# A change to a kernel

A Trainium2 kernel in Tile. Each change is traced through the code before it is run; then its result is given, and at the end why.

## The inputs

From the reference program:

~~~python
D_MODEL = 1024
BATCH = 1
SEQ = 256
DEPTH = 2
GRID_W = 64
CTX_LEN = 256
EPS = 1e-6
N_DIR = 2
D_CONV = D_MODEL // 4
D_MLSTM = D_MODEL // 2
D_LRU = D_MODEL // 4
D_MIX = D_CONV + D_MLSTM + D_LRU
CONV_WIDTH = 31
MLSTM_HEADS = 4
MLSTM_HD = D_MLSTM // MLSTM_HEADS
MLSTM_CHUNK = 128
LRU_HEADS = 4
LRU_BW = D_LRU // LRU_HEADS
LRU_CONV_WIDTH = 4
LRU_C = 8.0
SPLITS = (D_CONV, D_CONV, D_MLSTM, D_MLSTM, D_MLSTM, D_MLSTM,
          N_DIR * MLSTM_HEADS, N_DIR * MLSTM_HEADS, D_LRU, D_LRU)
IN_COLS = sum(SPLITS)
N_GROUPS = 4
EXPERTS_PER_GROUP = 4
N_EXPERTS = N_GROUPS * EXPERTS_PER_GROUP
TOP_K = 2
D_EXPERT = 512
kernel_name = 'hybrid_conv_mlstm_rglru_hmoe_dit'
~~~

The reference program's inputs, by name, type and shape:

~~~text
x: float32 [1, 256, 1024]
c: float32 [1, 1024]
ctx: float32 [1, 256, 1024]
c_ctx: float32 [1024]
w_mod: float32 [2, 1024, 6144]
b_mod: float32 [2, 6144]
norm1_g: float32 [2, 1024]
norm2_g: float32 [2, 1024]
w_in: float32 [2, 1024, 3088]
conv_w: float32 [2, 31, 256]
conv_b: float32 [2, 256]
conv_ln_g: float32 [2, 256]
conv_ln_b: float32 [2, 256]
mlstm_b_i: float32 [2, 2, 4]
mlstm_b_f: float32 [2, 2, 4]
mlstm_norm_g: float32 [2, 512]
lru_conv_w: float32 [2, 2, 4, 256]
lru_conv_b: float32 [2, 2, 256]
lru_w_a: float32 [2, 2, 4, 64, 64]
lru_b_a: float32 [2, 2, 256]
lru_w_x: float32 [2, 2, 4, 64, 64]
lru_b_x: float32 [2, 2, 256]
lru_lambda: float32 [2, 2, 256]
w_out: float32 [2, 1024, 1024]
w_rg: float32 [2, 1024, 4]
b_rg: float32 [2, 4]
w_re: float32 [2, 1024, 16]
b_re: float32 [2, 16]
w_gate: float32 [2, 16, 1024, 512]
w_up: float32 [2, 16, 1024, 512]
w_down: float32 [2, 16, 512, 1024]
final_g: float32 [1024]
~~~

## The kernel

This version passes the check below. Parts that the changes do not touch are left out, as marked.

~~~python
from contextlib import ExitStack
import concourse.bass as bass
import concourse.tile as tile
from concourse import mybir
from concourse._compat import with_exitstack
F32 = mybir.dt.float32
F32R = mybir.dt.float32r
I32 = mybir.dt.int32
AF = mybir.ActivationFunctionType
OP = mybir.AluOpType
AX = mybir.AxisListType
P = 128
D = 1024
KC = 8
NE = 16
EPS = 1e-6
BIG = 1e30
DH = 128
NTAP = 31
C_IDENT, C_MB0, C_MB1, C_TRI0, C_TRI1, C_STRICT, C_IOTA = [128 * i for i in range(7)]
C_MISC = 128 * 7
NCONST = C_MISC + 32
RING = 7
OVER = 6
RING2 = (1, 1)
ORDER = [4 * g + j for j in range(4) for g in (0, 2, 1, 3)]
@with_exitstack
def hybrid_kernel(ctx, tc, x, c, cx, c_ctx, w_mod, b_mod, norm1_g, norm2_g, w_in, conv_w, conv_b, conv_ln_g,
                  conv_ln_b, mlstm_b_i, mlstm_b_f, mlstm_norm_g, lru_conv_w, lru_conv_b, lru_w_a, lru_b_a,
                  lru_w_x, lru_b_x, lru_lambda, w_out, w_rg, b_rg, w_re, b_re, w_gate, w_up, w_down, final_g,
                  consts, out, dbg=None):
    nc = tc.nc
    V, S, G, T = nc.vector, nc.scalar, nc.gpsimd, nc.tensor
    keep = ctx.enter_context(tc.tile_pool(name="keep", bufs=1))
    ring = ctx.enter_context(tc.tile_pool(name="ring", bufs=RING))
    dram = ctx.enter_context(tc.tile_pool(name="dram", bufs=1, space=bass.MemoryType.DRAM))
    box = {}
    def show(name, ap):
        if dbg is not None and name in dbg:
            nc.sync.dma_start(dbg[name], ap)
    Yd = dram.tile([NE, P, D], F32, name="Yd", tag="Yd")
    cnt = [0]
    def bank(shape=(P, 512)):
        cnt[0] += 1
        return box["ps"].tile(list(shape), F32, tag="ps", name=f"ps{cnt[0]}", bufs=box["nps"])
    def kt(shape, dt=F32, name=None, tag=None, bufs=1):
        return keep.tile(list(shape), dt, name=name, tag=tag or name, bufs=bufs)
    blob = kt([P, NCONST], name="blob")
    nc.scalar.dma_start(blob[:, 0:P], consts[:, 0:P])
    ident = blob[:, C_IDENT:C_IDENT + P]
    maskb = [blob[:, C_MB0:C_MB0 + P], blob[:, C_MB1:C_MB1 + P]]
    tri = [blob[:, C_TRI0:C_TRI0 + P], blob[:, C_TRI1:C_TRI1 + P]]
# ... lines 53 to 58 left out
    def halves(a):
        return a[0].rearrange("(i p) d -> p i d", p=P)
    def hload(a, name, tag, pool=None):
        t = (pool or keep).tile([P, 2, D], F32, name=name, tag=tag, bufs=1)
        nc.sync.dma_start(t, halves(a))
        return t
    def pair(tag, name, dt=F32):
        return [kt([P, 4, 512], dt, name=f"{name}{h}", tag=f"{tag}{h}") for h in "ab"]
    ones = kt([P, P], name="ones")
    V.memset(ones, 1.0)
    def rows(a, s, **kw):
        return a.rearrange(s, **kw)
    r1 = "l (k p) -> (l k) p"
    r2 = "l d (k p) -> (l d k) p"
    groups = [
# ... lines 74 to 77 left out
        [("bm1", rows(b_mod[1], "(k p) -> k p", p=P)), ("ba", rows(lru_b_a, r2, p=P)),
         ("bx", rows(lru_b_x, r2, p=P)), ("lam", rows(lru_lambda, r2, p=P)),
         ("lcw", rows(lru_conv_w, "l d j (k p) -> (l d j k) p", p=P))],
        [("cw", rows(conv_w, "l j (k p) -> (l j k) p", p=P))],
    ]
    col = {}
    rtall = kt([P, 4, P], name="rtall", tag="uLa")
    rts = []
    for gi, grp in enumerate(groups):
        rt = rtall[:, gi]
        o = 0
        for name, ap in grp:
# ... lines 90 to 92 left out
            o += n
        rts.append((rt, o))
        if gi == 1:
            nc.scalar.dma_start(blob[:, P:], consts[:, P:])
    def columns(gi):
        rt, o = rts[gi]
        pc = kt([P, o], name=f"pc{gi}")
        ps = bank()
        T.transpose(ps[:, :o], rt[:o, :], ident[:o, :o])
        V.tensor_copy(pc, ps[:, :o])
        for name, _ in groups[gi]:
            _, o0, n = col[name]
            col[name] = pc[:, o0:o0 + n]
    cS = kt([P, KC, 32], name="cS")
    V.memset(cS, 0.0)
    cwh = kt([P, 2 * NTAP * 2], name="cwh")
# ... lines 109 to 111 left out
    def first_columns():
        columns(0)
        S.activation(cS[:, :, 0], col["c"], AF.Silu)
        S.activation(cS[:, :, 1], col["cc"], AF.Silu)
    def other_columns():
        for gi in (1, 2, 3):
            columns(gi)
        V.tensor_scalar(cwh, col["cw"], 0.5, None, op0=OP.mult)
        for name, t in halfs.items():
            V.tensor_scalar(t, col[name], 0.5, None, op0=OP.mult)
# ... lines 122 to 124 left out
        V.tensor_scalar(lt, lam, -1.0, 0.0, op0=OP.mult, op1=OP.max)
        V.scalar_tensor_tensor(lsp, lam, -1.0, lam, op0=OP.mult, op1=OP.min)
        S.activation(lsp, lsp, AF.Exp)
        S.activation(lsp, lsp, AF.Ln, bias=onec)
        V.tensor_tensor(lsp, lsp, lt, op=OP.add)
        V.tensor_scalar(scol, lsp, -4.0, None, op0=OP.mult)
        V.tensor_scalar(snh, lsp, 2.0, None, op0=OP.mult)
    bif, brt = [], []
    for l in range(2):
        t = kt([P, 16], name=f"bif{l}")
        nc.scalar.dma_start(t[:, 0:8], mlstm_b_i[l].rearrange("d h -> (d h)").partition_broadcast(P))
        nc.scalar.dma_start(t[:, 8:16], mlstm_b_f[l].rearrange("d h -> (d h)").partition_broadcast(P))
        bif.append(t)
        t = kt([P, 20], name=f"brt{l}")
        nc.scalar.dma_start(t[:, 0:4], b_rg[l].partition_broadcast(P))
        nc.scalar.dma_start(t[:, 4:20], b_re[l].partition_broadcast(P))
        brt.append(t)
    modc = [kt([P, 48, 2], name=f"modc{l}") for l in range(2)]
    s1 = [kt([P, KC, 2], name=f"s1_{l}") for l in range(2)]
    s2 = [kt([P, KC, 2], name=f"s2_{l}") for l in range(2)]
    wn = [0]
    def wtile(src, shape, pool=None):
        wn[0] += 1
        t = (pool or ring).tile(list(shape), F32, tag="w", name=f"w{wn[0]}")
        nc.sync.dma_start(t, src)
        return t
    def split(eng, hi, lo, raw):
        S.copy(hi, raw)
        eng.tensor_tensor(lo, raw, hi.bitcast(F32), op=OP.subtract)
    def wsplit(w, a):
        raw = wcols(w, a)
        wn[0] += 1
        hi, lo = [ring.tile([P, KC, 256], F32R, tag="w", name=f"w{wn[0]}{p}") for p in "hl"]
        for hf in range(2):
            sl = slice(4 * hf, 4 * hf + 4)
            split((V, G)[hf], hi[:, sl], lo[:, sl], raw[:, sl])
        return hi, lo
    def wcols(w, a, n=256):
        return wtile(w[:, a:a + n].rearrange("(k p) f -> p k f", p=P), [P, KC, n])
    def mod_mm(l, q, tmp):
        ps = bank()
        for hf in range(2):
            w = wcols(w_mod[l], q * 512 + hf * 256)
            for k in range(KC):
                j = k % 4
                T.matmul(ps[32 * j:32 * j + 32, hf * 256:hf * 256 + 256], cS[:, k, :], w[:, k, :],
                         start=(k < 4), stop=(k >= 4))
        mp = tmp.tile([P, 512], F32, tag="t2", name=f"mp{l}_{q}")
        S.copy(mp, ps)
        return mp
    def mod_fin(l, q, mp):
        ps2 = bank([P, 4, P])
        for f in range(4):
            T.transpose(ps2[:, f, :], mp[:, f * P:f * P + P], ident)
        mc = modc[l][:, 4 * q:4 * q + 4, :]
        V.tensor_reduce(mc, ps2.rearrange("p f (j m) -> p f m j", m=32)[:, :, 0:2, :], axis=AX.X, op=OP.add)
        b = col[f"bm{l}"][:, 4 * q:4 * q + 4]
        V.tensor_tensor(mc, mc, b.unsqueeze(2).to_broadcast([P, 4, 2]), op=OP.add)
    def mod_pair(l, q, tmp):
        mod_fin(l, q, mod_mm(l, q, tmp))
    def mod_scale(dst, l, ch, g):
        for m in range(2):
            V.scalar_tensor_tensor(dst[l][:, :, m], modc[l][:, 8 * ch:8 * ch + 8, m], 1.0,
                                   col[g][:, 8 * l:8 * l + 8], op0=OP.add, op1=OP.mult)
    def gate_rows(l, ch, pool, tag, ms, bufs=1):
        g = {}
        for m in ms:
            t = pool.tile([P, D], F32, tag=tag, name=f"gr{l}_{ch}_{m}", bufs=bufs)
            for hf in range(2):
                ps = bank()
                for f in range(4):
                    k = 8 * ch + 4 * hf + f
                    T.transpose(ps[:, f * P:f * P + P], modc[l][:, k, m:m + 1].to_broadcast([P, P]), ident)
                S.copy(t[:, hf * 512:hf * 512 + 512], ps)
            g[m] = t
        return g
    def rstd_of(src, tmp, tag="t4"):
        cnt[0] += 1
        ss = tmp.tile([P, 4], F32, tag="sm", name=f"ss{cnt[0]}")
        junk = tmp.tile([P, D], F32, tag=tag, name=f"jk{cnt[0]}")
        S.activation(junk, src, AF.Square, accum_out=ss[:, 0:1])
        V.tensor_scalar(ss[:, 1:2], ss[:, 0:1], 1.0 / D, EPS, op0=OP.mult, op1=OP.add)
        G.tensor_tensor(ss[:, 2:3], ss[:, 1:2], mhalf[:, 0:1], op=OP.pow)
        return ss[:, 2:3], junk
    def norm_nat(h, tmp, tag="t4"):
        xs = []
        for i in range(2):
            r, xn = rstd_of(h[:, i, :], tmp, tag)
            V.tensor_scalar(xn, h[:, i, :], r, None, op0=OP.mult)
            xs.append(xn)
        return xs
    def norm_T(xs, m, l, sc, ch, dst, lo, c0, perm, tmp):
        for kp in range(4):
            ps = bank([P, 2, 2, P])
            for kk in range(2):
                k = 2 * kp + kk
                for i in range(2):
                    T.transpose(ps[:, kk, i, :], xs[i][:, k * P:k * P + P], ident)
            k2 = slice(2 * (kp % 2), 2 * (kp % 2) + 2)
            d = dst[kp // 2][:, k2, c0:c0 + 256]
            if lo is None:
                raw = d
            else:
                cnt[0] += 1
                raw = tmp.tile([P, 2, 256], F32, "t2", f"un{cnt[0]}")
            for kk in range(2):
                k = 2 * kp + kk
                o = raw[:, kk]
                src = ps[:, kk].rearrange("p i t -> p (i t)")
                if perm:
                    o = o.rearrange("p (w r) -> p r w", r=4)
                    src = src.rearrange("p (r w) -> p r w", r=4)
                if kk == 0:
                    S.activation(o, src, AF.Identity, bias=modc[l][:, 8 * ch + k, m:m + 1],
                                 scale=sc[l][:, k, m:m + 1])
                else:
                    V.tensor_scalar(o, src, sc[l][:, k, m:m + 1], modc[l][:, 8 * ch + k, m:m + 1],
                                    op0=OP.mult, op1=OP.add)
            if lo is not None:
                split(V, d, lo[kp // 2][:, k2, c0:c0 + 256], raw)
    def thin1(w, srcs, nt, tmp, name):
        ps = bank()
        n = nt * P
        for si, src in enumerate(srcs):
            for k in range(KC):
                j = k % 4
                T.matmul(ps[32 * j:32 * j + 32, :n], w[:, k, :], src[k // 4][:, k % 4, :n],
                         start=(si == 0 and k < 4), stop=(si == len(srcs) - 1 and k >= 4))
        sb = tmp.tile([P, 512], F32, tag="t2", name=f"{name}s")
        S.copy(sb[:, :n], ps[:, :n])
        return sb
    def thin2(sb, nt):
        ps2 = bank([P, 4, P])
        for i in range(nt):
            T.transpose(ps2[:, i, :], sb[:, i * P:i * P + P], ident)
        return ps2.rearrange("p i (j m) -> p i m j", m=32)[:, 0:nt]
    def mixer(l, hs, fill):
        last = l == 1
        nseq = 1 if last else 2
        NO = 256 * nseq
        nto = 2 * nseq
        with tc.tile_pool(name=f"mx{l}", bufs=1, reuse_waits="tile") as mx, \
                tc.tile_pool(name=f"mp{l}", bufs=1, space=bass.MemoryType.PSUM, reuse_waits="tile") as mps:
            box["ps"], box["nps"] = mps, 8
            NB = {"t2": 4, "t4": 4, "q4": 6, "sm": 4}
            class tmp:
                @staticmethod
                def tile(shape, dt, tag, name, bufs=None):
                    return mx.tile(list(shape), dt, tag=tag, name=name, bufs=bufs or NB[tag])
            def t4(name, shape):
                return tmp.tile(shape, F32, "t4", f"{name}{l}")
            def q4(name, shape):
                return tmp.tile(shape, F32, "q4", f"{name}{l}")
            def t2(name, shape=(P, 512)):
                return tmp.tile(shape, F32, "t2", f"{name}{l}")
            def sm(name, shape, dt=F32, tag=None):
                return mx.tile(list(shape), dt, name=f"{name}{l}", tag=tag or name)
            def pump(n=1):
                for _ in range(n):
                    late = box.pop("late", None)
                    if fill:
                        box["late"] = fill.pop(0)(tmp)
                    if late:
                        late()
# ... lines 289 to 304 left out
            def U(u, k):
                return u[k // 4][:, k % 4, :]
            def zT(w, c0, n):
                ps = bank()
                hi, lo = w
                j = 0
                for a, b in ((hi, uh), (lo, uh), (hi, ul)):
                    for k in range(KC):
                        T.matmul(ps[:, :n], a[:, k, c0:c0 + P], U(b, k)[:, :n], start=(j == 0), stop=(j == 3 * KC - 1))
                        j += 1
                return ps
            def znat(ws, i):
                ps = bank()
                for hp, (hi, lo) in enumerate(ws):
                    j = 0
                    for a, b in ((hi, uh), (lo, uh), (hi, ul)):
                        for k in range(KC):
                            T.matmul(ps[:, 256 * hp:256 * hp + 256], U(b, k)[:, i * P:i * P + P], a[:, k, :],
                                     start=(j == 0), stop=(j == 3 * KC - 1))
                            j += 1
                return ps
# ... lines 326 to 338 left out
            AB = sm("AB", [P, 4, 64])
# ... lines 340 to 345 left out
            LT = sm("LT", [64, 4])
# ... lines 347 to 354 left out
            def gates1():
                gt["s"] = thin1(w16, [[t.bitcast(F32) for t in u] for u in (uh, ul)], 4, tmp, f"g{l}")
            def gates2():
                pg = thin2(gt["s"], 4)
                V.tensor_reduce(ig, pg[:, :, 0:16, :], axis=AX.X, op=OP.add)
                V.tensor_tensor(ig, ig, bif[l][:, None, :].to_broadcast([P, 4, 16]), op=OP.add)
                V.tensor_scalar(fm, ig[:, :, 8:16], 0.0, None, op0=OP.min)
                V.scalar_tensor_tensor(fe, ig[:, :, 8:16], -1.0, ig[:, :, 8:16], op0=OP.mult, op1=OP.min)
                S.activation(fe, fe, AF.Exp)
                S.activation(fe, fe, AF.Ln, bias=onec)
                for d in range(2):
                    V.tensor_tensor(Lf[:, :, 32 * d:32 * d + 4], fm[:, :, 4 * d:4 * d + 4],
                                    fe[:, :, 4 * d:4 * d + 4], op=OP.subtract)
# ... lines 368 to 381 left out
            def gates4():
                AT = t2("AT", (64, 4, P))
# ... lines 384 to 387 left out
                MT = t2("MT", (64, 4, P))
# ... lines 389 to 400 left out
            def gates5():
                pmn = bank([P, 4, 64])
                for i in range(4):
                    T.transpose(pmn[:, i, :], gt["MT"][:, i, :], ident[:64, :64])
                for d in range(2):
                    V.tensor_copy(Mn[:, :, 4 * d:4 * d + 4], pmn[:, :, 32 * d:32 * d + 4])
                V.tensor_tensor(emt, Mn, Bn, op=OP.add)
                S.activation(emt, emt, AF.Exp, scale=-1.0)
# ... lines 409 to 503 left out
            def st_tile(i):
                pS = bank([P, 4, P])
                for hd in range(4):
                    T.matmul(pS[:, hd, :], kT[:, hd, i * P:i * P + P], qT[:, hd, i * P:i * P + P],
                             start=True, stop=True)
                STs[i] = tmp.tile([P, 4, P], F32, "st", f"st{l}_{i}", 2)
                S.copy(STs[i], pS)
# ... lines 511 to 517 left out
            def chunk_a(n):
# ... lines 519 to 521 left out
                for d in range(2):
# ... lines 523 to 525 left out
                    for hd in range(4):
                        T.transpose(pM[:, hd, :], Mn[:, i, 4 * d + hd:4 * d + hd + 1].to_broadcast([P, P]), ident)
                    e = P - 1 if d == 0 else 0
                    nx = tmp.tile([P, 16], F32, "nx", f"nx{l}_{n}_{d}", 6)
# ... lines 530 to 533 left out
                    if n < 3:
# ... lines 535 to 542 left out
                        for hd in range(4):
                            T.transpose(pk[:, hd, :], kT[:, hd, i * P:i * P + P], ident)
                        for hd in range(4):
                            S.activation(kw[:, hd, :], pk[:, hd, :], AF.Copy, scale=nx[:, 8 + hd:9 + hd])
                    if outp:
                        X = X2_[:, d]
# ... lines 549 to 560 left out
            def chunk_b(n):
                for d in range(2):
                    i, outp, nx, kw, X, qs = ch_[n, d]
                    Cd = Cs[d]
                    if outp:
                        dn = tmp.tile([P, 8], F32, "dn", f"dn{l}_{n}_{d}", 4)
                        nums = []
                        for hp in range(2):
# ... lines 569 to 574 left out
                            V.tensor_copy(dn[:, 2 * hp:2 * hp + 2], pN[:, :, 128])
                            nums.append(pN)
                    if n < 3:
                        for hp in range(2):
# ... lines 579 to 601 left out
            if l == 0:
                z = q4("zero", [P, D])
                G.memset(z, 0.0)
                for e in range(0, NE, 2):
                    for ee in range(2):
                        nc.sync.dma_start(Yd[e + ee, 64:P, :], z[64 * ee:64 * ee + 64, :])
            wvs = [wsplit(w_in[l], 1536 + 256 * hp) for hp in range(2)]
            def v_tile(i):
                ps = znat(wvs, i)
                S.copy(va[:, i, :, 0:P], ps.rearrange("p (h e) -> p h e", h=4))
# ... lines 612 to 618 left out
            v_tile(3)
            pump()
            chunk_b(0)
            v_tile(0)
# ... lines 623 to 626 left out
            v_tile(1)
            pump()
            xnat = t4("xnat", [P, nto, 256])
            bst = sm("bst", [P, 4, 6])
            bag = sm("bag", [P, 4, 4])
            def ln_in():
                for i in range(nto):
                    ps = bank([P, 2, P])
                    for ch in range(2):
                        T.transpose(ps[:, ch, :], acc[:, ch].rearrange("p s t -> p (s t)")[:, i * P:i * P + P], ident)
                    flat = ps.rearrange("p c e -> p (c e)")
                    V.bn_stats(bst[:, i, :], flat)
                    V.bn_aggr(bag[:, i, 0:2], bst[:, i, :])
                    V.tensor_scalar(bag[:, i, 2:3], bag[:, i, 1:2], EPS, None, op0=OP.add)
                    G.tensor_tensor(bag[:, i, 3:4], bag[:, i, 2:3], mhalf[:, 0:1], op=OP.pow)
                    V.tensor_scalar(xnat[:, i, :], flat, bag[:, i, 0:1], bag[:, i, 3:4], op0=OP.subtract, op1=OP.mult)
            def unperm(t, *src):
                if last:
                    return (t.rearrange("p (r w) -> p w r", r=4),
                            *(a.rearrange("p (w r) -> p w r", r=4) for a in src))
                return (t, *src)
            def ln_out():
                for ch in range(2):
                    ps = bank()
                    for i in range(nto):
                        T.transpose(ps[:, i * P:i * P + P], xnat[:, i, ch * P:ch * P + P], ident)
                    ci = slice(2 * l + ch, 2 * l + ch + 1)
                    y, th = t2(f"y{ch}"), t2(f"th{ch}")
                    S.activation(th[:, :NO], ps[:, :NO], AF.Tanh, scale=halfs["lg"][:, ci], bias=halfs["lb"][:, ci])
                    S.activation(y[:, :NO], ps[:, :NO], AF.Identity, scale=halfs["lg"][:, ci], bias=halfs["lb"][:, ci])
                    m = t2(f"mc{ch}")
                    o, a, b = unperm(m[:, :NO], th[:, :NO], y[:, :NO])
                    V.scalar_tensor_tensor(o, a, 1.0, b, op0=OP.add, op1=OP.mult)
# ... lines 660 to 663 left out
            def lru_gate(ch):
                ps = zT(wgl, ch * P, NO)
                g1, g2 = t2(f"g1{ch}"), t2(f"g2{ch}")
                S.copy(g1[:, :NO], ps[:, :NO])
                G.tensor_tensor(g2[:, :NO], g1[:, :NO], g1[:, :NO], op=OP.mult)
                G.tensor_tensor(g2[:, :NO], g2[:, :NO], g1[:, :NO], op=OP.mult)
                V.scalar_tensor_tensor(g2[:, :NO], g2[:, :NO], 0.044715, g1[:, :NO], op0=OP.mult, op1=OP.add)
                S.activation(g2[:, :NO], g2[:, :NO], AF.Tanh, scale=0.7978845608028654)
                V.scalar_tensor_tensor(g1[:, :NO], g2[:, :NO], 1.0, g1[:, :NO], op0=OP.add, op1=OP.mult)
                m = t2(f"ml{ch}")
                o, a, b = unperm(m[:, :NO], rh[:, ch, :], g1[:, :NO])
                V.scalar_tensor_tensor(o, a, 0.5, b, op0=OP.mult, op1=OP.mult)
                split(V, mixOh[:, 2 + ch, :], mixOl[:, 2 + ch, :], m[:, :NO])
# ... lines 677 to 683 left out
            def o_tile(i):
                ps = znat(wos, i)
                ogs[i] = og = t2(f"og{i}")
                S.activation(og, ps, AF.Tanh, scale=0.5)
                V.scalar_tensor_tensor(og, og, 1.0, ngh, op0=OP.add, op1=OP.mult)
            def fin_a(i):
                mst = tmp.tile([P, 4, 6], F32, "mst", f"mst{l}_{i}", 2)
                mag = tmp.tile([P, 4, 4], F32, "mag", f"mag{l}_{i}", 2)
# ... lines 692 to 701 left out
            def fin_b(i):
                ps = bank([P, 4, P])
                for hd in range(4):
                    T.transpose(ps[:, hd, :], hacc[:, i, hd * P:hd * P + P], ident)
                if last:
                    hi, lo = (m.rearrange("p h (r w) -> p h w r", r=4)[:, :, 32 * i:32 * i + 32, :]
                              for m in (mixM[0], mixM[1]))
                    src = ps.rearrange("p h (w r) -> p h w r", r=4)
                    for hd in range(4):
                        split(V, hi[:, hd], lo[:, hd], src[:, hd])
                else:
                    split(V, mixM[0][:, i], mixM[1][:, i], ps)
# ... lines 714 to 718 left out
            else:
                mixM[0] = sm("mixMh", [P, nto, 4, P], F32R, tag="C")
                mixM[1] = kt([P, nto, 4, P], F32R, name=f"mixMl{l}", tag="hl")
            ot = (0, 1) if last else (2, 3, 0, 1)
            for n, i in enumerate(ot):
                o_tile(i)
                fin_a(i)
                if n == 0:
                    ln_out()
                if n > 0:
                    fin_b(ot[n - 1])
            pump(100)
            mod_scale(s2, l, 4, "n2")
            fin_b(ot[-1])
# ... lines 733 to 735 left out
            def MX(p, k, i):
                if 2 <= k < 6:
                    return mixM[p][:, k - 2, i * P:i * P + P] if last else mixM[p][:, i, k - 2, :]
                return (mixOh, mixOl)[p][:, k % 4, i * P:i * P + P]
            def w_o(qd, ip):
# ... lines 741 to 744 left out
                for i in range(2):
                    j = 0
                    for a, p in ((hi, 0), (lo, 0), (hi, 1)):
                        for k in kord:
                            T.matmul(ps[:, i, :], MX(p, k, 2 * ip + i), a[:, k, :], start=(j == 0),
                                     stop=(j == 3 * KC - 1))
                            j += 1
                yt = t2(f"yt{qd}{ip}", (P, 2, 256))
                V.tensor_tensor(yt, ps, gr[ip][:, None, 256 * qd:256 * qd + 256].to_broadcast([P, 2, 256]),
                                op=OP.mult)
# ... lines 755 to 760 left out
            else:
                hs = [hload(x, "hl", "uLa"), hload(cx, "hc", "uLb")]
                for qd, ip in ((0, 1), (1, 1), (0, 0), (1, 0), (2, 1), (2, 0), (3, 1), (3, 0)):
                    w_o(qd, ip)
            for m, h in enumerate(hs):
                show(f"h{m}_a{l}", h)
        return hs
    def moe(l, hs, fill):
        last = l == 1
        NT = 2 if last else 4
        NTOK = NT * P
        with tc.tile_pool(name=f"mo{l}", bufs=1, reuse_waits="tile") as mo, \
                tc.tile_pool(name=f"op{l}", bufs=1, space=bass.MemoryType.PSUM, reuse_waits="tile") as ops:
            box["ps"], box["nps"] = ops, 6
            NB = {"t2": 3, "t4": 2, "gr": NT // 2, "sm": 4, "t8": 2}
            def mt(name, shape, dt=F32, tag=None, bufs=1):
                return mo.tile(list(shape), dt, name=f"{name}{l}", tag=tag or name, bufs=bufs)
            class tmp:
                @staticmethod
                def tile(shape, dt, tag, name, bufs=None):
                    return mo.tile(list(shape), dt, tag=tag, name=name, bufs=bufs or NB[tag])
            ne = [-1]
            slots = ["r"] * RING + ["m"] * RING2[l] + (["hl", "uTa", "uTb"], ["uLa", "uLb", "uTa", "uTb"])[l]
            def ewt(src, shape):
                wn[0] += 1
                ne[0] += 1
                kind = slots[ne[0] % len(slots)]
                if kind == "r":
                    t = ring.tile(list(shape), F32, tag="w", name=f"w{wn[0]}")
                elif kind == "m":
                    t = mo.tile(list(shape), F32, tag="w2", name=f"w{wn[0]}", bufs=RING2[l])
                else:
                    t = kt(shape, name=f"w{wn[0]}", tag=kind)
                nc.sync.dma_start(t, src)
                return t
            vT = pair("uT", f"vT{l}")
            for mm in range(NT // 2 - 1, -1, -1):
                norm_T(norm_nat(hs[mm], tmp, ("t4", "gr")[mm]), mm, l, s2, 3, vT, None, 256 * mm, False, tmp)
            pl = thin2(thin1(box["wr"], [vT], NT, tmp, f"r{l}"), NT)
            lg = mt("lg", [P, NT, 20])
            V.tensor_reduce(lg, pl[:, :, 0:20, :], axis=AX.X, op=OP.add)
            V.tensor_tensor(lg, lg, brt[l][:, None, :].to_broadcast([P, NT, 20]), op=OP.add)
            d4 = desc4[:, None, :].to_broadcast([P, NT, 4])
            def bc(t, n=4):
                return t.unsqueeze(2).to_broadcast([P, NT, n])
            m4 = [mt(f"m4_{j}", [P, NT, 4]) for j in range(6)]
            m1 = [mt(f"m1_{j}", [P, NT]) for j in range(8)]
            def first_max(src, oh, mx_):
                V.tensor_reduce(mx_, src, axis=AX.X, op=OP.max)
                V.tensor_tensor(oh, src, bc(mx_), op=OP.is_ge)
                V.tensor_tensor(oh, oh, d4, op=OP.mult)
                V.tensor_reduce(m1[7], oh, axis=AX.X, op=OP.max)
                V.tensor_tensor(oh, oh, bc(m1[7]), op=OP.is_equal)
# ... lines 814 to 817 left out
            V.tensor_reduce(m1[1], eg, axis=AX.X, op=OP.add)
            e16 = mt("e16", [P, NT, 4, 4])
            for i in range(NT):
                V.tensor_tensor(e16[:, i], lg[:, i, 4:20].rearrange("p (g j) -> p g j", g=4),
# ... lines 822 to 833 left out
            V.tensor_tensor(w2, w1, m1[4], op=OP.mult)
            A1 = mt("A1", [P, NT, 4, 4])
            A2 = mt("A2", [P, NT, 4, 4])
            for i in range(NT):
                for A, oh in ((A1, oh1), (A2, oh2)):
# ... lines 839 to 841 left out
            AA = mt("AA", [P, NT, NE])
            V.tensor_tensor(AA, A1, A2, op=OP.add)
            vh = mt("vh", [P, NT, D], F32R)
            vl = mt("vl", [P, NT, D], F32R)
            for i in range(NT):
                for hf in range(2):
                    ps = bank()
                    for f in range(4):
                        T.transpose(ps[:, f * P:f * P + P], vT[hf][:, f, i * P:i * P + P], ident)
                    sl = slice(512 * hf, 512 * hf + 512)
                    S.copy(vh[:, i, sl], ps)
                    V.tensor_tensor(vl[:, i, sl], ps, vh[:, i, sl].bitcast(F32), op=OP.subtract)
            AAf = AA.rearrange("p i e -> p (i e)")
            pp = bank([P, 2, NT, NE])
            T.matmul(pp[:, 0].rearrange("p i e -> p (i e)"), strict, AAf, start=True, stop=True)
            T.matmul(pp[:, 1].rearrange("p i e -> p (i e)"), ones, AAf, start=True, stop=True)
            run = mt("run", [P, NT, NE])
            pos = mt("pos", [P, NT, NE])
            V.tensor_copy(run[:, 0, :], pp[:, 1, 0, :])
            for i in range(1, NT):
                V.tensor_tensor(run[:, i, :], run[:, i - 1, :], pp[:, 1, i, :], op=OP.add)
            V.tensor_copy(pos[:, 0, :], pp[:, 0, 0, :])
            V.tensor_tensor(pos[:, 1:, :], run[:, 0:NT - 1, :], pp[:, 0, 1:, :], op=OP.add)
            pm1 = mt("pm1", [P, NT, NE])
            V.scalar_tensor_tensor(pm1, pos, 1.0, AA, op0=OP.add, op1=OP.mult)
            cnti = mt("cnti", [P, NE + 1], I32)
            cntf = mt("cntf", [P, NE + 1])
            V.tensor_copy(cntf[:, 0:NE], run[:, NT - 1, :])
            V.tensor_reduce(cntf[:, NE:NE + 1], cntf[:, 0:NE], axis=AX.X, op=OP.max)
            V.tensor_copy(cnti, cntf)
            fits = mt("fits", [P, NT, NE])
            V.tensor_scalar(fits, pos, float(P) - 0.5, None, op0=OP.is_lt)
            row = mt("row", [P, NT, NE])
            V.tensor_tensor(row, pos, fits, op=OP.mult)
            V.tensor_tensor(row, row, ebase[:, None, :].to_broadcast([P, NT, NE]), op=OP.add)
            rowf = mt("rowf", [P, 2, NT])
            rowi = mt("rowi", [P, 2, NT], I32)
            wsel = mt("wsel", [P, 2, NT])
            Wt = mt("Wt", [P, NT, NE])
            wtmp = mt("wtmp", [P, NT, NE])
            for cc, (A, w) in enumerate(((A1, w1), (A2, w2))):
                V.tensor_tensor(wtmp, A, row, op=OP.mult)
                V.tensor_reduce(rowf[:, cc, :], wtmp, axis=AX.X, op=OP.add)
                V.tensor_tensor(wtmp, A, bc(w, NE), op=OP.mult)
                if cc == 0:
                    V.tensor_copy(Wt, wtmp)
# ... lines 888 to 894 left out
            X2 = ops.tile([P, 512], F32, name=f"X2_{l}", tag="X2")
            Y2 = ops.tile([P, 512], F32, name=f"Y2_{l}", tag="Y2")
# ... lines 897 to 899 left out
            def onehot(pr):
                P2 = tmp.tile([P, NT, 256], F32R, "t4", f"P2_{l}_{pr}")
                for j in range(2):
                    e = ORDER[2 * pr + j]
                    for i in range(NT):
                        V.tensor_scalar(P2[:, i, j * P:j * P + P], iota1, pm1[:, i, e:e + 1], None, op0=OP.is_equal)
                XT = tmp.tile([P, KC, 256], F32, "t8", f"XT{l}_{pr}")
                st[pr] = XT, P2
            def gather(pr, cp):
                XT, P2 = st[pr]
                ps = bank([P, 2, 256])
                for cc in range(2):
                    k = 2 * cp + cc
                    n = 0
                    for i in range(NT):
                        for v in (vh, vl):
                            T.matmul(ps[:, cc, :], v[:, i, k * P:k * P + P], P2[:, i, :], start=(n == 0),
                                     stop=(n == 2 * NT - 1))
                            n += 1
                if cp % 2 == 0:
                    S.copy(XT[:, 2 * cp:2 * cp + 2, :], ps)
                else:
                    V.tensor_copy(XT[:, 2 * cp:2 * cp + 2, :], ps)
            def load_w(e):
                ws = [None] * 4
                for hf in range(2):
                    for g, w in enumerate((w_gate, w_up)):
                        ws[2 * g + hf] = ewt(w[l, e, 512 * hf:512 * hf + 512, :].rearrange("(k p) f -> p k f", p=P),
                                             [P, 4, 512])
                for hf in range(2):
                    ws.append(ewt(w_down[l, e, 256 * hf:256 * hf + 256, :].rearrange("(k p) f -> p k f", p=P),
                                  [P, 2, D]))
                return ws
            def gu(x, b, ps, ws):
                XT = st[x // 2][0]
                c0 = (x % 2) * P + (0, 64, 96)[b]
                w, q = (64, 512) if b == 0 else (32, 256)
                o0 = 256 if b == 2 else 0
                for k in range(KC):
                    for t in range(P // w):
                        g, f0 = (t, 0) if b == 0 else (t // 2, 256 * (t % 2))
                        T.matmul(ps[w * t:w * t + w, o0:o0 + q], XT[:, k, c0:c0 + w],
                                 ws[2 * g + k // 4][:, k % 4, f0:f0 + q], start=(k == 0), stop=(k == KC - 1))
            def evac(x, b, ps):
                gs = tmp.tile([P, 512], F32, "t2", f"gs{l}_{x}_{b}")
                S.copy(gs, ps)
                return gs
            def act(x, b, gs):
                pt = bank([P, 4, P])
                for f in range(4):
                    T.transpose(pt[:, f, :], gs[:, f * P:f * P + P], ident)
                sg = tmp.tile([P, 4, 64], F32, "sg", f"sg{l}_{x}_{b}", 2)
                hT = tmp.tile([P, 4, 64], F32, "hT", f"hT{l}_{x}_{b}", 3)
                S.activation(sg, pt[:, :, 0:64], AF.Silu)
                V.tensor_tensor(hT, sg, pt[:, :, 64:128], op=OP.mult)
                return hT
            def down(b, hT, ps, ws):
                w, q = (64, 512) if b == 0 else (32, 256)
                o0 = 256 if b == 2 else 0
                for k in range(4):
                    if b == 0:
                        hk = hT[:, k, :]
                    else:
                        hk = hT[:, 2 * (b - 1) + k % 2, 32 * (k // 2):32 * (k // 2) + 32]
                    for t in range(P // w):
                        T.matmul(ps[w * t:w * t + w, o0:o0 + q], hk, ws[4 + k // 2][:, k % 2, q * t:q * t + q],
                                 start=(k == 0), stop=(k == 3))
            def store(x, b, ps, n_s):
                e = ORDER[x]
                Y = tmp.tile([P, 512], F32, "Y", f"Y{l}_{x}_{b}", 3)
                if b == 0:
                    S.copy(Y, ps)
                    nc.scalar.dma_start(Yd[e, 0:64, :].rearrange("s (h f) -> h s f", f=512), Y)
                else:
                    V.tensor_copy(Y, ps)
                    for c in range(2):
                        s0 = 64 + 32 * c
                        nc.scalar.dma_start(Yd[e, s0:s0 + 32, :].rearrange("s (h f) -> h s f", f=256),
                                            Y[:, 256 * c:256 * c + 256], cond=(n_s > s0))
            def overflow():
                n_any = nc.values_load(cnti[0:1, NE:NE + 1], min_val=0, max_val=NTOK)
                with tc.If(n_any > P):
                    cw = mt("cw", [P, NT, NE + 1])
                    cw2 = mt("cw2", [P, NT, NE])
                    V.memset(cw, 0.0)
                    vT = pair("uT", f"vTo{l}")
                    for i in range(NT):
                        for hf in range(2):
                            vn = tmp.tile([P, 512], F32, "t2", f"vn{i}{hf}")
                            sl = slice(512 * hf, 512 * hf + 512)
                            V.tensor_tensor(vn, vh[:, i, sl].bitcast(F32), vl[:, i, sl].bitcast(F32), op=OP.add)
                            ps = bank([P, 4, P])
                            for f in range(4):
                                T.transpose(ps[:, f, :], vn[:, f * P:f * P + P], ident)
                            V.tensor_copy(vT[hf][:, :, i * P:i * P + P], ps)
                    V.scalar_tensor_tensor(cw[:, :, 0:NE], pm1, float(P) + 0.5, Wt, op0=OP.is_gt, op1=OP.mult)
                    with tc.For_i(0, NE, 1) as ei:
                        def lw(w, a, b, shape):
                            src = w[l][bass.ds(ei, 1), a:b, :].rearrange("o (k p) f -> p (o k) f", p=P)
                            wn[0] += 1
                            t = ring.tile(shape, F32, tag="w", name=f"w{wn[0]}")
                            nc.sync.dma_start(t, src)
                            return t
                        g = [lw(w_gate, 512 * q, 512 * q + 512, [P, 4, 512]) for q in range(2)]
                        u = [lw(w_up, 512 * q, 512 * q + 512, [P, 4, 512]) for q in range(2)]
                        dn = [lw(w_down, 256 * q, 256 * q + 256, [P, 2, D]) for q in range(2)]
                        for i in range(NT):
                            pgu = [bank(), bank()]
                            for w, ps in zip((g, u), pgu):
                                for k in range(KC):
                                    T.matmul(ps, vT[k // 4][:, k % 4, i * P:i * P + P], w[k // 4][:, k % 4, :], start=(k == 0),
                                             stop=(k == KC - 1))
                            fh = mo.tile([P, 512], F32, tag="t2", name=f"fh{i}", bufs=3)
                            S.activation(fh, pgu[0], AF.Silu)
                            V.tensor_tensor(fh, fh, pgu[1], op=OP.mult)
                            V.tensor_scalar(fh, fh, cw[:, i, 0:1], None, op0=OP.mult)
                            pt = bank()
                            for f in range(4):
                                T.transpose(pt[:, f * P:f * P + P], fh[:, f * P:f * P + P], ident)
                            ht = mo.tile([P, 512], F32, tag="t2", name=f"ft{i}", bufs=3)
                            V.tensor_copy(ht, pt)
                            hh = hs[i // 2][:, i % 2, :]
                            for hf in range(2):
                                py = bank()
                                for k in range(4):
                                    T.matmul(py, ht[:, k * P:k * P + P], dn[k // 2][:, k % 2, 512 * hf:512 * hf + 512],
                                             start=(k == 0), stop=(k == 3))
                                yt = mo.tile([P, 512], F32, tag="t2", name=f"fy{i}{hf}", bufs=3)
                                sl = slice(512 * hf, 512 * hf + 512)
                                V.tensor_tensor(yt, py, gr[i // 2][:, sl], op=OP.mult)
                                V.tensor_tensor(hh[:, sl], hh[:, sl], yt, op=OP.add)
                        V.tensor_copy(cw2, cw[:, :, 1:NE + 1])
                        V.tensor_copy(cw[:, :, 0:NE], cw2)
            onehot(0)
            for cp in range(4):
                gather(0, cp)
            for x in range(NE):
                e = ORDER[x]
                ws = load_w(e)
                pr = x // 2 + 1
                more = pr < NE // 2
                if more and x % 2 == 0:
                    onehot(pr)
                n_e = T.value_load(cnti[0:1, e:e + 1], min_val=0, max_val=NTOK)
                n_s = nc.values_load(cnti[0:1, e:e + 1], engines=(mybir.EngineType.Activation,), min_val=0,
                                     max_val=NTOK)
                pa = bank()
                gu(x, 0, pa, ws)
                ga = evac(x, 0, pa)
                with tc.If(n_e > 64):
                    gu(x, 1, X2, ws)
                    with tc.If(n_e > 96):
                        gu(x, 2, X2, ws)
                gb = evac(x, 1, X2)
                if more:
                    gather(pr, 2 * (x % 2))
                hA = act(x, 0, ga)
                hB = act(x, 1, gb)
                if more:
                    gather(pr, 2 * (x % 2) + 1)
                py = bank()
                down(0, hA, py, ws)
                store(x, 0, py, n_s)
                with tc.If(n_e > 64):
                    down(1, hB, Y2, ws)
                    with tc.If(n_e > 96):
                        down(2, hB, Y2, ws)
                store(x, 1, Y2, n_s)
                if x == OVER:
                    gr = gate_rows(l, 5, mo, "gr", (0,) if last else (0, 1), NT // 2)
                    overflow()
            Yf = Yd.rearrange("e s d -> (e s) d")
            while fill:
                pend = fill.pop(0)(tmp)
                pend()
            ys = []
            for i in range(NT):
                y = tmp.tile([P, 2, D], F32, "t8", f"yl{l}_{i}") if i < 2 else \
                    kt([P, 2, D], name=f"yl{l}_{i}", tag=f"uT{'ab'[i - 2]}")
                ys.append(y)
                for cc in range(2):
                    G.indirect_dma_start(out=y[:, cc, :], out_offset=None, in_=Yf,
                                         in_offset=bass.IndirectOffsetOnAxis(ap=rowi[:, cc, i:i + 1], axis=0),
                                         bounds_check=NE * P - 1, oob_is_err=False)
            hn = [hs[0]] if last else [kt([P, 2, D], name="hn", tag="hl"), hs[1]]
            for i in range(NT):
                h, y = hs[i // 2][:, i % 2, :], ys[i]
                S.activation(y[:, 0, :], y[:, 0, :], AF.Copy, scale=wsel[:, 0, i:i + 1])
                for hf in range(2):
                    sl = slice(512 * hf, 512 * hf + 512)
                    V.scalar_tensor_tensor(y[:, 0, sl], y[:, 1, sl], wsel[:, 1, i:i + 1], y[:, 0, sl],
                                           op0=OP.mult, op1=OP.add)
                    V.tensor_tensor(y[:, 0, sl], y[:, 0, sl], gr[i // 2][:, sl], op=OP.mult)
                    G.tensor_tensor(hn[i // 2][:, i % 2, sl], h[:, sl], y[:, 0, sl], op=OP.add)
            hs = hn
            for mm, h in enumerate(hs):
                show(f"h{mm}_b{l}", h)
            if last:
                fg = tmp.tile([P, D], F32, "t4", "fg")
# ... lines 1099 to 1104 left out
    def mod_late(l, q, tmp):
        mp = mod_mm(l, q, tmp)
        def fin():
            mod_fin(l, q, mp)
            if (l, q) == (1, 3):
                mod_scale(s1, 1, 1, "n1")
        return fin
# ... lines 1112 to 1117 left out
_INS = ['x', 'c', 'ctx', 'c_ctx', 'w_mod', 'b_mod', 'norm1_g', 'norm2_g', 'w_in', 'conv_w', 'conv_b', 'conv_ln_g',
        'conv_ln_b', 'mlstm_b_i', 'mlstm_b_f', 'mlstm_norm_g', 'lru_conv_w', 'lru_conv_b', 'lru_w_a', 'lru_b_a',
        'lru_w_x', 'lru_b_x', 'lru_lambda', 'w_out', 'w_rg', 'b_rg', 'w_re', 'b_re', 'w_gate', 'w_up', 'w_down',
        'final_g']
_OUTS = [((1, 256, 1024), 'float32')]
# ... lines 1123 to 1139 left out
def kernel(**inputs):
# ... lines 1141 to 1147 left out
    for name in _INS + ['consts']:
        a = _constants() if name == 'consts' else _np.ascontiguousarray(inputs[name])
        arrays[f"in_{name}_dram"] = a
        args.append(nc.dram_tensor(f"in_{name}_dram", a.shape, _mybir.dt.from_np(a.dtype), kind="ExternalInput").ap())
    for i, (shape, dtype) in enumerate(_OUTS):
        dt = _mybir.dt.from_np(_np.dtype(dtype))
        args.append(nc.dram_tensor(f"out_{i}_dram", shape, dt, kind="ExternalOutput").ap())
    with _tile.TileContext(nc) as tc:
        hybrid_kernel(tc, *args)
    r = _run(nc, [arrays], core_ids=[0])
    got = tuple(r.results[0][f"out_{i}_dram"] for i in range(len(_OUTS)))
    return got[0]
~~~

## The check

Each version is built for the chip and then run in the instruction-level simulator with its race detector on. The run must end, and the outputs must be finite and agree with the reference within bounds. A version can fail by a data race, a semaphore race, a deadlock, NaN or inf, wrong values, a read of memory that it has not written, or a refusal by the build. The simulator fills memory that was never written with NaN and refuses most reads of bytes that still belong to an earlier tile. Tile gives a tile its slot at its first write; tiles of one tag take their slots in the order in which the code first writes them, while other ready work may be reordered; a deadlock over slots is found when the kernel is built.

## Change 1, to the kernel above

~~~diff
--- before.py
+++ after.py
@@ -21,7 +21,7 @@
 C_MISC = 128 * 7
 NCONST = C_MISC + 32
 RING = 7
-OVER = 6
+OVER = 2
 RING2 = (1, 1)
 ORDER = [4 * g + j for j in range(4) for g in (0, 2, 1, 3)]
 @with_exitstack
@@ -780,7 +780,10 @@
                 def tile(shape, dt, tag, name, bufs=None):
                     return mo.tile(list(shape), dt, tag=tag, name=name, bufs=bufs or NB[tag])
             ne = [-1]
-            slots = ["r"] * RING + ["m"] * RING2[l] + (["hl", "uTa", "uTb"], ["uLa", "uLb", "uTa", "uTb"])[l]
+            slots = ["m"] * RING2[l] + (["hl", "uTa", "uTb"], ["uLa", "uLb", "uTa", "uTb"])[l]
+            n_r = 6 * (OVER + 1) % (len(slots) + RING)
+            assert n_r <= RING
+            slots = ["r"] * n_r + slots + ["r"] * (RING - n_r)
             def ewt(src, shape):
                 wn[0] += 1
                 ne[0] += 1
@@ -793,10 +796,20 @@
                     t = kt(shape, name=f"w{wn[0]}", tag=kind)
                 nc.sync.dma_start(t, src)
                 return t
+            def pump(n=1):
+                for _ in range(n):
+                    late = box.pop("late", None)
+                    if fill:
+                        box["late"] = fill.pop(0)(tmp)
+                    if late:
+                        late()
+            pump(2)
             vT = pair("uT", f"vT{l}")
             for mm in range(NT // 2 - 1, -1, -1):
                 norm_T(norm_nat(hs[mm], tmp, ("t4", "gr")[mm]), mm, l, s2, 3, vT, None, 256 * mm, False, tmp)
-            pl = thin2(thin1(box["wr"], [vT], NT, tmp, f"r{l}"), NT)
+            rs = thin1(box["wr"], [vT], NT, tmp, f"r{l}")
+            pump()
+            pl = thin2(rs, NT)
             lg = mt("lg", [P, NT, 20])
             V.tensor_reduce(lg, pl[:, :, 0:20, :], axis=AX.X, op=OP.add)
             V.tensor_tensor(lg, lg, brt[l][:, None, :].to_broadcast([P, NT, 20]), op=OP.add)
@@ -851,6 +864,7 @@
                     sl = slice(512 * hf, 512 * hf + 512)
                     S.copy(vh[:, i, sl], ps)
                     V.tensor_tensor(vl[:, i, sl], ps, vh[:, i, sl].bitcast(F32), op=OP.subtract)
+            pump(2)
             AAf = AA.rearrange("p i e -> p (i e)")
             pp = bank([P, 2, NT, NE])
             T.matmul(pp[:, 0].rearrange("p i e -> p (i e)"), strict, AAf, start=True, stop=True)
@@ -920,16 +934,22 @@
                     S.copy(XT[:, 2 * cp:2 * cp + 2, :], ps)
                 else:
                     V.tensor_copy(XT[:, 2 * cp:2 * cp + 2, :], ps)
-            def load_w(e):
-                ws = [None] * 4
-                for hf in range(2):
-                    for g, w in enumerate((w_gate, w_up)):
-                        ws[2 * g + hf] = ewt(w[l, e, 512 * hf:512 * hf + 512, :].rearrange("(k p) f -> p k f", p=P),
-                                             [P, 4, 512])
-                for hf in range(2):
-                    ws.append(ewt(w_down[l, e, 256 * hf:256 * hf + 256, :].rearrange("(k p) f -> p k f", p=P),
-                                  [P, 2, D]))
-                return ws
+            wt = []
+            def ahead(done, less=0):
+                while len(wt) < min(6 * NE, 6 * done + len(slots) - less):
+                    x, j = divmod(len(wt), 6)
+                    e = ORDER[x]
+                    if j < 4:
+                        w, hf = (w_gate, w_up)[j % 2], j // 2
+                        src = w[l, e, 512 * hf:512 * hf + 512, :].rearrange("(k p) f -> p k f", p=P)
+                        wt.append(ewt(src, [P, 4, 512]))
+                    else:
+                        hf = j - 4
+                        src = w_down[l, e, 256 * hf:256 * hf + 256, :].rearrange("(k p) f -> p k f", p=P)
+                        wt.append(ewt(src, [P, 2, D]))
+            def load_w(x):
+                g0, u0, g1, u1, d0, d1 = wt[6 * x:6 * x + 6]
+                return [g0, g1, u0, u1, d0, d1]
             def gu(x, b, ps, ws):
                 XT = st[x // 2][0]
                 c0 = (x % 2) * P + (0, 64, 96)[b]
@@ -979,19 +999,10 @@
             def overflow():
                 n_any = nc.values_load(cnti[0:1, NE:NE + 1], min_val=0, max_val=NTOK)
                 with tc.If(n_any > P):
-                    cw = mt("cw", [P, NT, NE + 1])
+                    cw = ring.tile([P, NT, NE + 1], F32, tag="w", name=f"cw{l}")
                     cw2 = mt("cw2", [P, NT, NE])
                     V.memset(cw, 0.0)
-                    vT = pair("uT", f"vTo{l}")
-                    for i in range(NT):
-                        for hf in range(2):
-                            vn = tmp.tile([P, 512], F32, "t2", f"vn{i}{hf}")
-                            sl = slice(512 * hf, 512 * hf + 512)
-                            V.tensor_tensor(vn, vh[:, i, sl].bitcast(F32), vl[:, i, sl].bitcast(F32), op=OP.add)
-                            ps = bank([P, 4, P])
-                            for f in range(4):
-                                T.transpose(ps[:, f, :], vn[:, f * P:f * P + P], ident)
-                            V.tensor_copy(vT[hf][:, :, i * P:i * P + P], ps)
+                    vT = tmp.tile([P, KC, P], F32, "t4", f"vTo{l}")
                     V.scalar_tensor_tensor(cw[:, :, 0:NE], pm1, float(P) + 0.5, Wt, op0=OP.is_gt, op1=OP.mult)
                     with tc.For_i(0, NE, 1) as ei:
                         def lw(w, a, b, shape):
@@ -1004,10 +1015,18 @@
                         u = [lw(w_up, 512 * q, 512 * q + 512, [P, 4, 512]) for q in range(2)]
                         dn = [lw(w_down, 256 * q, 256 * q + 256, [P, 2, D]) for q in range(2)]
                         for i in range(NT):
+                            for hf in range(2):
+                                vn = tmp.tile([P, 512], F32, "t2", f"vn{i}{hf}")
+                                sl = slice(512 * hf, 512 * hf + 512)
+                                V.tensor_tensor(vn, vh[:, i, sl].bitcast(F32), vl[:, i, sl].bitcast(F32), op=OP.add)
+                                ps = bank([P, 4, P])
+                                for f in range(4):
+                                    T.transpose(ps[:, f, :], vn[:, f * P:f * P + P], ident)
+                                V.tensor_copy(vT[:, 4 * hf:4 * hf + 4, :], ps)
                             pgu = [bank(), bank()]
                             for w, ps in zip((g, u), pgu):
                                 for k in range(KC):
-                                    T.matmul(ps, vT[k // 4][:, k % 4, i * P:i * P + P], w[k // 4][:, k % 4, :], start=(k == 0),
+                                    T.matmul(ps, vT[:, k, :], w[k // 4][:, k % 4, :], start=(k == 0),
                                              stop=(k == KC - 1))
                             fh = mo.tile([P, 512], F32, tag="t2", name=f"fh{i}", bufs=3)
                             S.activation(fh, pgu[0], AF.Silu)
@@ -1030,12 +1049,13 @@
                                 V.tensor_tensor(hh[:, sl], hh[:, sl], yt, op=OP.add)
                         V.tensor_copy(cw2, cw[:, :, 1:NE + 1])
                         V.tensor_copy(cw[:, :, 0:NE], cw2)
+            ahead(0)
             onehot(0)
             for cp in range(4):
                 gather(0, cp)
             for x in range(NE):
                 e = ORDER[x]
-                ws = load_w(e)
+                ws = load_w(x)
                 pr = x // 2 + 1
                 more = pr < NE // 2
                 if more and x % 2 == 0:
@@ -1065,13 +1085,12 @@
                     with tc.If(n_e > 96):
                         down(2, hB, Y2, ws)
                 store(x, 1, Y2, n_s)
+                ahead(x + 1, RING if x == OVER else 0)
                 if x == OVER:
                     gr = gate_rows(l, 5, mo, "gr", (0,) if last else (0, 1), NT // 2)
                     overflow()
+                    ahead(x + 1)
             Yf = Yd.rearrange("e s d -> (e s) d")
-            while fill:
-                pend = fill.pop(0)(tmp)
-                pend()
             ys = []
             for i in range(NT):
                 y = tmp.tile([P, 2, D], F32, "t8", f"yl{l}_{i}") if i < 2 else \
~~~

### Trace

1. Hunks in order.
 - `OVER` 6 → 2: the expert index after which `gate_rows` and `overflow()` are emitted.
 - `slots`: the list is rotated so that `n_r` ring entries come first; tags "w" (ring), "w2", "hl", "uTa", "uTb", "uLa", "uLb".
 - A local `pump` and calls `pump(2)`, `pump()`, `pump(2)`: fill items use tag "t2" in `mo`, "w" in `ring`, PSUM tag "ps".
 - `thin2(thin1(...))` is split around a `pump()`: tile `rs`, tag "t2".
 - `load_w` becomes a list `wt` filled by `ahead(done, less)`; `load_w(x)` only picks six tiles.
 - `overflow`: `cw` moves from its own tag in `mo` to `ring` tag "w"; `vT` becomes one "t4" tile, rebuilt for each i inside the loop.
 - `ahead(0)` before the first gather, `ahead(x + 1, RING if x == OVER else 0)` after each expert, and `ahead(x + 1)` after overflow.
 - The `while fill` drain at the end is removed.

2. Slot list. For l=0 the other tags are m, hl, uTa, uTb: 4, so the total is 11, and `n_r = 6 * 3 % 11` = 7. The assert `n_r <= RING` holds (7 ≤ 7). Positions 0–6 are r, 7 is m, 8 hl, 9 uTa, 10 uTb. For l=1 the others number 5 and the total is 12; 18 % 12 = 6. Positions 0–5 are r, 6 m, 7 uLa, 8 uLb, 9 uTa, 10 uTb, 11 r. Both lists hold seven "r", matching the ring's `bufs=RING`. The asserts close.

3. Weight order. `divmod(len(wt), 6)` gives j = 0 gate half 0, 1 up half 0, 2 gate half 1, 3 up half 1, 4 and 5 down. `g0, u0, g1, u1, d0, d1` is returned as `[g0, g1, u0, u1, d0, d1]`, and `gu` indexes `2 * g + k // 4`: gate 0, 1 and up 2, 3. `down` uses `4 + k // 2`. The indices agree. `ORDER[x]` in `ahead` matches the `e` of the main loop.

4. Prefetch depth in ordinary trips, l=0. `ahead(0)`: tiles 0..10. After x=0: limit 6 + 11 = 17, tiles 11..16. Tile 11 takes position 0, last held by tile 0 of expert 0, already read. After x=1: limit 12 + 11 = 23, tiles 17..22; tile 22 takes position 0 from tile 11, which is expert 1's last. Each reload follows the previous reader in code order, so ordinary trips do not block. At the last trips `min(6 * NE, ...)` caps at 96, and `load_w(15)` takes 90..95. That closes.

5. Do uTa and uTb in `ahead(0)` collide with `vT`? The last printed reads of `vT` are the transposes into `ps` for `vh`, which stand before `ahead(0)`. With bufs=1 the weight waits for that release, and none of those readers waits on the weight. Closed by order.

6. The trip x=2. After expert 2, `ahead(3, 7)` has the limit 18 + 11 − 7 = 22. Is anything loaded here, and is anything in the ring? `len(wt)` is already 23 from step 4, so the `while` runs no trip. Live tiles of expert 3 are then 18..22: 18 % 11 = 7 m, 19 → hl, 20 → uTa, 21 → uTb, 22 → 0, which is "r". So `less` does not keep the ring free: tile 22, expert 3's `d0`, sits in a ring slot. For l=1: after x=1 the limit was 12 + 12 = 24, and the live tiles are 18..23; 18..22 map to 6..10, the five non-ring tags, and 23 % 12 = 11 is "r", expert 3's `d1`. One ring slot is occupied in both layers.

7. Ring demand inside `overflow()`. `cw = ring.tile([P, NT, NE + 1], F32, tag="w", ...)` takes one. `lw` makes `ring.tile(shape, F32, tag="w", ...)` six times: two g, two u, two dn. That is seven. With tile 22 there are eight tiles of one tag for seven slots.

8. Can one of the eight be released early? Tile 22 is read in `down(...)` of x=3, through `ws[4 + k // 2]`. That stands after the overflow block, and an If is scheduled as one unit, so instructions outside cannot enter it. `cw` is first written by `V.memset(cw, 0.0)` and read by `V.tensor_scalar(fh, fh, cw[:, i, 0:1], ...)` and by the shift `V.tensor_copy(cw2, cw[:, :, 1:NE + 1])` at the end of the loop body, so it lives through the whole loop. The six weights are read for every i in `range(NT)`.

9. Could the last weight, `dn[1]`, wait for `g[0]` to be freed by hoisting all gate matmuls forward? The last gate matmul needs `vT` of i = NT−1, built from `vn` in tag "t2". Tiles of one tag are first written in code order, and `fy` tiles of i=0, tag "t2", precede `vn` of i=1. `fy` reads `py`, whose k=2,3 matmuls read `dn[k // 2]` = `dn[1]`. So `g[0]` cannot be freed before `dn[1]` is written, and `dn[1]` has no slot before something is freed. Nor can tile 22's consumer run first, because it needs `hT`, made from `gs` of x=3, tag "t2", which is first written after the block's "t2" tiles. The wait closes on itself. Earlier ring tiles (17 and below) are all read by x=2 and give the seven-slot total, no more.

10. Does the run-time condition `n_any > P` avoid this? Slots are assigned at build for the traced block whether or not the branch is taken, so the cycle stands regardless of the routing. The code before the change reached overflow with no expert-7 weight loaded, because `load_w` stood at the top of each trip; its six `lw` tiles fitted in seven slots, and `cw` was elsewhere.

11. Remaining places. "t4" in overflow: bufs is 2. `onehot(2)` at x=2 makes P2 of pair 2, which is still read by `gather` at x=3; `P2` of pair 1 is finished after its gathers at x=1. So `vT` gets the second slot: no block. Its size KC·P = 1024 floats equals NT·256 for l=0, and D-sized "t4" tiles exist for l=1.

12. New transposes of `vn` write F32 into `ps` and `V.tensor_copy` evacuates them to `vT[:, 4 * hf:4 * hf + 4, :]`, shape [P, 4, P] on both sides; `T.matmul` reads `vT[:, k, :]`. VectorE reading PSUM is legal by the Trainium skill's page on PSUM, and the write for the next i waits on the matmul reads. That closes.

13. Pumps: each pending `mp` holds one of three "t2" slots, leaving two for `rs` and the rest, and the weights come from `ring` before `ahead(0)`. Whether five pump calls empty `fill` depends on left-out lines after `mod_late`; nothing is concluded from it. `gate_rows` reads `modc` chunk 5.

14. Weighing. The ring count is exact and independent of scheduling and data: 1 prefetched tile + 1 `cw` + 6 weights against 7 slots, first in layer 0 at x=2. The build should find a cycle over the slots of tag "w" before anything is simulated. The unseen fill list is at most a later, possible fault. The forecast is a deadlock.

Verdict before the run: it deadlocks (chance of passing: 4 in 100).

### Result

The version deadlocked.

~~~text
DeadlockException: Deadlock detected!
Tile w100_4646 (needed by I-4647, InstDMACopy from kernel.py::797) is waiting for a slot of tag 'w2' of pool 'mo0' (bufs=1); all of that tag's slots are held by w83_3878.
Tile w101_4648 (needed by I-4649, InstDMACopy from kernel.py::797) is waiting for a slot of tag 'hl' of pool 'keep' (bufs=1); all of that tag's slots are held by w84_3880.
Tile w102_4650 (needed by I-4651, InstDMACopy from kernel.py::797) is waiting for a slot of tag 'uTa' of pool 'keep' (bufs=1); all of that tag's slots are held by w85_3882.
Tile w103_4652 (needed by I-4653, InstDMACopy from kernel.py::797) is waiting for a slot of tag 'uTb' of pool 'keep' (bufs=1); all of that tag's slots are held by w86_3884.
Tile cw0_4149 (needed by I-4148, BassTileConditionalBlock from kernel.py::1001) is waiting for a slot of tag 'w' of pool 'ring' (bufs=7); only 1 of that tag's slots is held (by w87_3886), but this control-flow block can't start until as many are free as its body uses.
If the tiles on a line above must be live at the same time, raise bufs= for their tag or give some of them another tag.
  line 1174, in kernel: with _tile.TileContext(nc) as tc:
~~~

## Trying a fix

Steps 6 and 7 found it: `w87`, holding the ring's one occupied slot, is tile 22, loaded by `ahead(2)`; `cw0` and six weights need all seven. `less` must apply before `OVER` too: limits 22 and 23, instead of 23 and 24, after x=1.

~~~diff
--- before.py
+++ after.py
@@ -1086,5 +1086,5 @@
                         down(2, hB, Y2, ws)
                 store(x, 1, Y2, n_s)
-                ahead(x + 1, RING if x == OVER else 0)
+                ahead(x + 1, max(0, RING - 6 * (OVER - x)) if x <= OVER else 0)
                 if x == OVER:
                     gr = gate_rows(l, 5, mo, "gr", (0,) if last else (0, 1), NT // 2)
~~~

After x=1, `less` is 1, so layer 0 stops at 22 tiles and layer 1 at 23; the tiles beyond expert 2 then lie only outside the ring. All seven slots come free for `cw` and six weights, and the last `ahead(x + 1)` loads the rest. Seven of seven leaves no margin. The fill list is likely four items, which five pumps drain; a longer one or a hidden fault in the loop's `vT` remains the risk. Chance of passing: 83 in 100.

The patched version passed the check.

The run confirms that holding back one weight at x=1 lets both layers' overflow blocks be placed; the patched version was not run on a chip. The patch cures the fault for the check. It gives up one weight's early load per layer, now issued after the overflow block. The cap could also stand in the `while` limit of `ahead`. The four fill items were a guess at left-out lines, which the pass does not prove. Nor does the pass show that `n_any > P` held, so the loop's new `vT` need not have run.

## Why change 1 failed

The rule is the message's own: a control-flow block "can't start until as many are free as its body uses". A prefetched tile whose reader has to stay behind the block, as `down` of x=3 does here, cannot make room for it. Before the change, `load_w` stood at the top of each trip, so the next expert's weights were requested only after the block, and the block's own ring tiles fitted.

On a chip. The build stops while the instructions are being ordered, so no program exists and nothing reaches a chip.

The trace in hindsight. The forecast of a deadlock was right. Steps 6 and 7 decided it and hold, as does step 10's claim that the run-time condition does not matter at build.

Step 13 is false in "five pump calls": there are three, `pump(2)`, `pump()`, `pump(2)`, making five trips. Its doubt about `fill` rested on left-out lines; the patched version has the same pumps and passed, so they caused no fault in the check.

Step 9 argued that no weight could be released midway through the body. The message shows that the wait falls earlier: the block waits at its start for all its slots, and not at `dn[1]` inside the body.

To carry over. For each tag that a control-flow block such as a `tc.If` uses, count the slots of that tag the body uses (at most `bufs`) and add the tiles of that tag written before the block that the body does not use and whose last reader must come after it; the sum must not exceed `bufs`. Recount when a tile moves into the tag or a load moves ahead of the block. Check also that a prefetch limit such as `less` takes effect before the earlier call has already passed it.
